# A change to a kernel

A Trainium2 kernel in raw Bass. Each change is traced through the code before it is run; then its result is given, and at the end why.

## The inputs

From the reference program:

~~~python
D_MODEL = 1024
BATCH = 1
SEQ = 128
DEPTH = 2
DEC_BATCH = 1
DEC_SEQ = 128
PAST_LEN = 128
GRID_W = 64
HEAD_DIM = 64
W_GROUP = D_MODEL // 4
H_GDN = W_GROUP // HEAD_DIM
H_RET = W_GROUP // HEAD_DIM
H_NAT = W_GROUP // HEAD_DIM
SC_WIDTH = W_GROUP
GDN_CONV = 3
SC_CONV = 3
CHUNK = 64
WIN_ROWS = 8
WIN_COLS = 16
QBLOCK = 128
ROPE_BASE = 10000.0
N_GROUPS = 4
EXPERTS_PER_GROUP = 8
N_EXPERTS = N_GROUPS * EXPERTS_PER_GROUP
TOP_K = 2
EXPERT_FF = 256
EPS = 1e-6
IN_SIZES = (3 * W_GROUP, W_GROUP, 2 * H_GDN, 2 * H_GDN, 3 * W_GROUP, W_GROUP, 3 * W_GROUP, 3 * SC_WIDTH)
IN_WIDTH = 3 * W_GROUP + W_GROUP + 4 * H_GDN + 4 * W_GROUP + 3 * W_GROUP + 3 * SC_WIDTH
kernel_name = 'hybrid_diffusion_parallel_heads_step'
~~~

The reference program's inputs, by name, type and shape:

~~~text
x_prompt: float32 [1, 128, 1024]
x_sample: float32 [1, 128, 1024]
state_gdn: float32 [1, 2, 2, 4, 64, 64]
state_ret: float32 [1, 2, 2, 4, 64, 64]
cache_nat_k: float32 [1, 2, 128, 4, 64]
cache_nat_v: float32 [1, 2, 128, 4, 64]
c: float32 [1, 1024]
c_ctx: float32 [1024]
ada_w: float32 [2, 1024, 6144]
ada_b: float32 [2, 6144]
norm_mix_w: float32 [2, 1024]
norm_ffn_w: float32 [2, 1024]
w_in: float32 [2, 1024, 3600]
gdn_conv_w: float32 [2, 3, 768]
gdn_a_log: float32 [2, 2, 4]
gdn_dt_bias: float32 [2, 2, 4]
gdn_norm_w: float32 [2, 64]
ret_gamma_logit: float32 [2, 2, 4]
nat_q_norm_w: float32 [2, 64]
nat_k_norm_w: float32 [2, 64]
nat_rpb: float32 [2, 4, 15, 31]
sc_conv_w: float32 [2, 3, 256]
w_out: float32 [2, 1024, 1024]
router_group_w: float32 [2, 1024, 4]
router_group_b: float32 [2, 4]
router_expert_w: float32 [2, 1024, 32]
router_expert_b: float32 [2, 32]
moe_w_gate: float32 [2, 32, 1024, 256]
moe_w_up: float32 [2, 32, 1024, 256]
moe_w_down: float32 [2, 32, 256, 1024]
~~~

## The kernel

This version passes the check below. Parts that the changes do not touch are left out, as marked.

~~~python
import math
from contextlib import ExitStack
import numpy as np
import concourse.bass as bass
from concourse import mybir
F32 = mybir.dt.float32
I32 = mybir.dt.int32
F32R = mybir.dt.float32r
ACT = mybir.ActivationFunctionType
ALU = mybir.AluOpType
AX = mybir.AxisListType
P = 128
D_MODEL, DEPTH = 1024, 2
KT = D_MODEL // P
NS = 2
TOK = NS * P
HEADS, HD = 4, 64
GRID_W, WIN_ROWS, WIN_COLS = 64, 8, 16
N_GROUPS, PER_GROUP, FF = 4, 8, 256
N_EXPERTS = N_GROUPS * PER_GROUP
QUAD, CAP = 4, 32
QUADS = N_EXPERTS // QUAD
GATE_UP, DOWN, DOWN_LAST = 0, 3, 2
PIECES = 2
PIECE_LANDINGS = {GATE_UP: 2 * QUADS, DOWN: QUADS, DOWN_LAST: 1}
ROUTER = N_GROUPS + N_EXPERTS
EPS = 1e-6
BIG = 1e30
QK_SCALE = HD ** -0.5
LEVELS = 7
RING, SLOT = 4, 6144
ADA_SLOTS, IN_SLOTS, OUT_SLOTS = 8, 5, 3
HEAD_SLOTS = ADA_SLOTS + IN_SLOTS + OUT_SLOTS
ADA_TILES = 6
ADA_FIRST = 3
ADA_UNITS = ADA_TILES * KT
def ada_piece(s, level):
    own = ADA_FIRST + (2 if s == 0 else 4)
    if level < 0:
        return own, 0, 2 * ADA_UNITS // 3
    if level == 0:
        return own, 2 * ADA_UNITS // 3, ADA_UNITS // 3
    if s == 0:
        return ADA_FIRST + 3, (level - 1) * (ADA_UNITS // 6), ADA_UNITS // 6
    return None, 0, 0
def inverse_count(s, level, g, transposed, lowest):
    per_group = 4 * (LEVELS - 1 - lowest) + 2
    if level == LEVELS - 1:
        return s * per_group + per_group - 1 + g
    return s * per_group + 4 * (level - lowest) + 2 * g + 1 + transposed
def slot_base(l, j):
    return l * (16 * HEAD_SLOTS // RING + 16 * PIECE_LANDINGS.get(j, 0))
def head_landed(l, n):
    return slot_base(l, n % RING) + 16 * (n // RING + 1)
def piece_landed(l, q, i):
    turns = {GATE_UP: 2 * (q + 1), DOWN: q + 1, DOWN_LAST: 1}[i]
    return slot_base(l, i) + 16 * HEAD_SLOTS // RING + 16 * turns
def ada_load(i):
    return i if i < ADA_FIRST else i + IN_SLOTS
def in_load(i):
    return ADA_FIRST + i
def out_load(i):
    return ADA_SLOTS + IN_SLOTS + i
TOKCOLS = 16 + 2 * HEADS * HD
OUT_TILES = (4, 2, 2)
assert HEAD_SLOTS % RING == 0 and QUAD * CAP == P and QUAD * SLOT == RING * SLOT
def layout(*parts):
    at, out = 0, {}
    for name, width in parts:
        out[name] = slice(at, at + width)
        at += width
    return out, at
CONST, CONST_W = layout(
# ... lines 74 to 77 left out
PARAM, PARAM_W = layout(
# ... lines 79 to 82 left out
ARENA, ARENA_W = layout(
# ... lines 84 to 86 left out
GROUP_W = 8 * 512
PER = dict(
# ... lines 89 to 102 left out
    ga_mm=16, ga_act=8, ga_dve=8, st_mm=8, st_act=8, silu=8, act_dve=8, tr_mm=8, act_t=8,
    d_mm=8, y_act=8, y_dve=8, sc_mm=8, piece_mm=PIECES * QUADS, y_mm=4,
)
def build_trunk(nc, src, dst):
    with ExitStack() as ctx:
        def sb(name, *shape):
            return ctx.enter_context(nc.sbuf_tensor(name, list(shape), F32))
        def two_types(name, *shape):
            with nc.sbuf_tensor(name, list(shape), F32) as plain:
                pass
            rounded = ctx.enter_context(nc.sbuf_tensor(name + "_r", list(shape), F32R))
            return plain, rounded
        with nc.sbuf_tensor("ring_all", [P, RING * SLOT], F32) as ring_all:
            pass
        ring, ring_r = zip(*(two_types(f"ring{j}", P, SLOT) for j in range(RING)))
        xT = sb("xT", P, KT, TOK)
        hT, hT_r = two_types("hT", P, KT, TOK)
# ... lines 120 to 146 left out
        most = ctx.enter_context(nc.sbuf_tensor("most", [P, 1], I32))
        ps = ctx.enter_context(nc.psum_tensor("ps", [P, 8, 512], F32))
        sem = {name: ctx.enter_context(nc.semaphore(name)) for name in PER}
        slot_in = [ctx.enter_context(nc.semaphore(f"slot_in{j}")) for j in range(RING)]
        const_in = ctx.enter_context(nc.semaphore("const_in"))
        cond_in = ctx.enter_context(nc.semaphore("cond_in"))
        cond_zero = ctx.enter_context(nc.semaphore("cond_zero"))
        cond_e = ctx.enter_context(nc.semaphore("cond_silu"))
        state_out = ctx.enter_context(nc.semaphore("state_out"))
        kv_out = ctx.enter_context(nc.semaphore("kv_out"))
        y_out = ctx.enter_context(nc.semaphore("y_out"))
        gen = {name: ctx.enter_context(nc.semaphore("gen_" + name))
               for name in ("go", "in", "gu", "silu", "act", "tr", "t")}
        chain_dve = ctx.enter_context(nc.semaphore("chain_dve"))
        chain_act = ctx.enter_context(nc.semaphore("chain_act"))
        def C(name):
            return const[:, CONST[name]]
        def Q(name):
            return param[:, PARAM[name]]
        def A(name):
            return arena[:, ARENA[name]]
        def bc(ap, *shape):
            return ap.broadcast_to([P, *shape])
# ... lines 170 to 186 left out
        def group(g, part):
            at = g0 + g * GROUP_W + part * 512
            return arena[:, at:at + 512].rearrange("p (h c) -> p h c", h=HEADS)
# ... lines 190 to 194 left out
        MOE, MOE_W = layout(
            ("norm2", 2048), ("ht", 2 * D_MODEL), ("sel", 2 * N_EXPERTS * CAP), ("selw", 2 * N_EXPERTS * CAP), ("xg", 2 * D_MODEL),
            ("sel_t", 2 * TOK), ("g_silu", FF), ("gat", FF), ("act_t", FF), ("ysb", D_MODEL),
            ("mask", 2 * N_EXPERTS), ("rank", 2 * N_EXPERTS), ("gen_t", 2 * TOK))
        assert MOE_W <= ARENA_W
        def M(name):
            return arena[:, MOE[name]]
        h_lo = hT_r[:]
        ph_hi, pw_hi = (arena_r[:, ARENA["gpad"]].rearrange("p (k t) -> p k t", k=KT),
                        [arena_r[:, at:at + 2048].rearrange("p (k n) -> p k n", k=KT) for at in (ARENA["norm"].start, ARENA["npad"].start)])
        ht = M("ht").rearrange("p (s n) -> p s n", s=2)
        sel, selw = (M(name).rearrange("p (s e c) -> p s e c", s=2, e=N_EXPERTS) for name in ("sel", "selw"))
        sel_cols, selw_cols = (M(name).rearrange("p (s n) -> p s n", s=2) for name in ("sel", "selw"))
        xg = M("xg").rearrange("p (b k c) -> p b k c", b=2, k=KT)
        sel_t = M("sel_t").rearrange("p (b t) -> p b t", b=2)
        g_silu, gat, act_t, ysb = M("g_silu"), M("gat"), M("act_t"), M("ysb")
        mask, rank = (M(name).rearrange("p (s e) -> p s e", s=2) for name in ("mask", "rank"))
        gen_t = M("gen_t").rearrange("p (k t) -> p k t", k=2)
        piece_at = {GATE_UP: slice(0, QUAD * 4096), DOWN: slice(QUAD * 4096, QUAD * SLOT)}
        def up_gate(e, k):
            slot = ring_all[:, piece_at[GATE_UP]].rearrange("p (e w k n) -> p e w k n", e=QUAD, w=2, k=KT)
            return slot[:, e, :, k, :]
        def down_rows(kk, e, half):
            slot = ring_all[:, piece_at[DOWN]].rearrange("p (e k h n) -> p e k h n", e=QUAD, k=2, h=2)
            return slot[:, e, kk, half, :]
        norm2 = arena[:, 0:2048]
        nat_s = norm[:, 0:1536]
        nat_t = A("raw")[:, 0:1536]
        ef = arena[:, ARENA["sb"].start:ARENA["sb"].start + 512].rearrange("p (h c) -> p h c", h=HEADS)
        eb = arena[:, ARENA["sb"].start + 512:ARENA["sb"].start + 1024].rearrange("p (h c) -> p h c", h=HEADS)
        qx = arena[:, ARENA["ub"].start:ARENA["ub"].start + 512].rearrange("p (d j c) -> p d j c", d=2, j=2)
        ret_a = norm[:, 0:1024].rearrange("p (s h c) -> p s h c", s=2, h=HEADS)
        ret_kd = norm[:, 1024:1536].rearrange("p (d n) -> p d n", d=2)
        upto = [C("upto_f"), C("upto_b")]
        after = [C("after_f"), C("after_b")]
        s_gdn = Q("s_gdn").rearrange("p (d j c) -> p d j c", d=2, j=2)
        s_ret = Q("s_ret").rearrange("p (d j c) -> p d j c", d=2, j=2)
        ck = Q("ck").rearrange("p (h c) -> p h c", h=HEADS)
        cv = Q("cv").rearrange("p (h c) -> p h c", h=HEADS)
        def bank(b, width=512):
            return ps[:, b, 0:width]
        def heads(ap):
            return ap.rearrange("p (h c) -> p h c", h=HEADS)
        def unit_slot(v):
            return 1 + v // 3, slice(v % 3 * 2 * P, (v % 3 + 1) * 2 * P)
        def tiles768(ap, cols):
            return ap.rearrange("p (k n) -> p k n", k=KT)[:, :, cols]
        def proj_bank(u):
            return (u + 2) % 8
        block = ctx.enter_context(nc.Block())
        def rise(layer, name, n):
            return layer * PER[name] + n
        class Links:
            def __init__(self):
                self.count = 0
            def next(self):
                self.count += 1
                return self.count
            def restart(self):
                self.count = 0
        @block.sync
        def _(sp):
            sp.dma_start(condT, src["condT"]).then_inc(cond_in, 16)
            def ring_in(n, what):
                rows, width = what
                sp.dma_start(ring[n % RING][:, 0:width], rows).then_inc(slot_in[n % RING], 16)
            loads = [None] * HEAD_SLOTS
            for i in range(ADA_SLOTS):
                loads[ada_load(i)] = ("ada_w", i, SLOT, "ada_mm", i + 1)
            for i in range(IN_SLOTS):
                loads[in_load(i)] = ("w_feat", i - 1, SLOT, "proj_mm", 3 * i + 3)
            loads[in_load(0)] = ("w_tok", None, KT * TOKCOLS, "proj_mm", 3)
            for i in range(OUT_SLOTS):
                loads[out_load(i)] = ("w_out", sum(OUT_TILES[:i]) * KT * P, OUT_TILES[i] * KT * P, "out_mm", i + 1)
            def head_slot(l, i):
                name, part, width, _, _ = loads[i]
                if name == "w_tok":
                    return src[name][l], width
                if name == "w_out":
                    return src[name][l][:, part:part + width], width
                return src[name][l, part], width
            def slot_free(l, i):
                if i < HEAD_SLOTS:
                    _, _, _, name, n = loads[i]
                    sp.wait_ge(sem[name], rise(l, name, n))
                else:
                    sp.wait_ge(sem["piece_mm"], rise(l, "piece_mm", i - HEAD_SLOTS + 1))
            gate_up_to = ring_all[:, piece_at[GATE_UP]].rearrange("p (e r) -> p e r", e=QUAD)
            down_to = ring_all[:, piece_at[DOWN]].rearrange("p (e r) -> p e r", e=QUAD)
            def gate_up_in(four, pair):
                e2 = slice(2 * pair, 2 * pair + 2)
                sp.dma_start(gate_up_to[:, e2, :], four[e2, :, 0:4096].rearrange("e p r -> p e r")).then_inc(slot_in[GATE_UP], 16)
            def down_in(four):
                sp.dma_start(down_to, four[:, :, 4096:SLOT].rearrange("e p r -> p e r")).then_inc(slot_in[DOWN], 16)
            def down_half_in(four, kk, piece):
                half = slice(kk * D_MODEL, (kk + 1) * D_MODEL)
                sp.dma_start(down_to[:, :, half], four[:, :, 4096:SLOT][:, :, half].rearrange("e p r -> p e r")).then_inc(slot_in[piece], 16)
            for l in range(DEPTH):
                for i in range(HEAD_SLOTS):
                    if i >= RING:
                        slot_free(l, i - RING)
                    elif l > 0:
                        slot_free(l - 1, HEAD_SLOTS + (QUADS - 1) * PIECES + int(piece_at[DOWN].start < (i + 1) * SLOT))
                    ring_in(i, head_slot(l, i))
                    if l == 0 and i == 0:
                        sp.dma_start(xT[:], src["xT"]).then_inc(const_in, 16)
                        sp.dma_start(const[:], src["const"]).then_inc(const_in, 16)
                    if i == RING - 1:
                        if l > 0:
                            sp.wait_ge(sem["layer_done"], l + 1)
                        sp.dma_start(param[:], src["param"][l]).then_inc(sem["param_dma"], 16)
                four = src["moe"][l, 0:QUAD]
                slot_free(l, HEAD_SLOTS - RING)
                slot_free(l, HEAD_SLOTS - RING + 1)
                gate_up_in(four, 0)
                slot_free(l, HEAD_SLOTS - RING + 2)
                gate_up_in(four, 1)
                slot_free(l, HEAD_SLOTS - RING + 3)
                down_in(four)
                for q in range(1, QUADS):
                    four = src["moe"][l, q * QUAD:(q + 1) * QUAD]
                    sp.wait_ge(sem["piece_mm"], rise(l, "piece_mm", PIECES * (q - 1) + 1))
                    gate_up_in(four, 0)
                    gate_up_in(four, 1)
                    sp.wait_ge(sem["piece_mm"], rise(l, "piece_mm", PIECES * q))
                    if q < QUADS - 1:
                        down_in(four)
                    else:
                        down_half_in(four, 0, DOWN)
                        down_half_in(four, 1, DOWN_LAST)
            sp.wait_ge(sem["layer_done"], DEPTH + 1)
            sp.dma_start(dst["yT"], xT[:]).then_inc(y_out, 16)
            sp.wait_ge(y_out, 16)
        @block.tensor
        def _(pe):
            mm = nc.tensor.matmul
            def in_slot(l, i):
                pe.wait_ge(slot_in[i % RING], head_landed(l, i))
            with pe.Fori(0, DEPTH) as l:
                pe.wait_ge(cond_e, 1)
                pe.wait_ge(sem["layer_done"], rise(l, "layer_done", 1))
                def ada(i, bank_in, units=range(ADA_UNITS)):
                    if units[0] == 0:
                        in_slot(l, ada_load(i))
                    slot = ring[ada_load(i) % RING][:]
                    for u in units:
                        m, k = divmod(u, KT)
                        lead = 2 * (ADA_TILES - 1 - m)
                        j = 32 * (k % 4)
                        last = mm(ps[j:j + 32, bank_in, 0:P], condp[:, k, lead:lead + 32], slot[:, k * 768 + m * P:k * 768 + (m + 1) * P],
                                  start=u < 4, stop=u >= ADA_UNITS - 4, tile_position=(0, j), skip_group_check=True)
                    if units[-1] == ADA_UNITS - 1:
                        last.then_inc(sem["ada_mm"], 1)
                def ada_transpose(i, bank_out):
                    pe.wait_ge(const_in, 32)
                    pe.wait_ge(sem["ada_row"], rise(l, "ada_row", i + 1))
                    mm(ps[:, bank_out, 0:2 * ADA_TILES], adarow[:], C("fold"),
                       start=True, stop=True).then_inc(sem["ada_tr"], 1)
                def norm_sum(squares, part, bank_in, tiles):
                    pe.wait_ge(sem["norm_sq"], rise(l, "norm_sq", part))
                    for k in tiles:
                        last = mm(bank(bank_in, TOK), C("ones"), squares[:, k * TOK:(k + 1) * TOK], start=k == 0, stop=k == KT - 1)
                    if tiles[-1] == KT - 1:
                        last.then_inc(sem["norm_mm"], 1)
# ... lines 359 to 371 left out
                pe.wait_ge(sem["h_dve"], rise(l, "h_dve", 1))
                slot = ring[in_load(0) % RING][:]
                in_slot(l, in_load(0))
                for s in range(NS):
                    for k in range(KT):
                        last = mm(bank(proj_bank(s)), hT[:, k, s * P:(s + 1) * P],
                                  slot[:, k * TOKCOLS + 16:(k + 1) * TOKCOLS], start=k == 0, stop=k == KT - 1)
                    last.then_inc(sem["proj_mm"], 1)
                for s in range(NS):
                    for k in range(KT):
                        last = mm(ps[:, proj_bank(2), 16 * s:16 * s + 16], hT[:, k, s * P:(s + 1) * P],
                                  slot[:, k * TOKCOLS:k * TOKCOLS + 16], start=k == 0, stop=k == KT - 1)
                last.then_inc(sem["proj_mm"], 1)
                free_of = {8: ("proj_dve", 1), 9: ("proj_dve", 2), 10: ("proj_dve", 3), 11: ("proj_act", 1),
# ... lines 386 to 478 left out
                def half_blocks(out, h, left, right):
                    for c in range(2):
                        part = slice(HD * c, HD * (c + 1))
                        last = mm(ps[part, out, h * P + HD * c:h * P + HD * (c + 1)], left[:, h, part], right[:, h, part],
                                  start=True, stop=True, tile_position=(0, HD * c), skip_group_check=True)
                    return last
                for s in range(NS):
# ... lines 486 to 592 left out
                    for j in range(2):
                        parts = [(group(g, 7)[:, 2 * j + i, :], group(g, 1)[:, 2 * j + i, :]) for g in range(2) for i in range(2)]
                        if s == 1:
                            parts += [(s_gdn[:, d, j, :], qdec[:, d, j, :]) for d in range(2)]
                        for n, (v, p) in enumerate(parts):
                            last = mm(ps[:, 6, j * P:(j + 1) * P], v, p, start=n == 0, stop=n == len(parts) - 1)
                    last.then_inc(sem["go_mm"], 1)
# ... lines 600 to 612 left out
                first = [sum(OUT_TILES[:i]) for i in range(OUT_SLOTS + 1)]
                for i, tiles in enumerate(OUT_TILES):
                    in_slot(l, out_load(i))
                    slot = ring[out_load(i) % RING][:]
                    for m in range(tiles):
                        f = first[i] + m
                        for k in range(KT):
                            at = (k * tiles + m) * P
                            last = mm(ps[:, f // 2, (f % 2) * TOK:(f % 2 + 1) * TOK], slot[:, at:at + P],
                                      hT[:, k, :], start=k == 0, stop=k == KT - 1)
                    last.then_inc(sem["out_mm"], 1)
# ... lines 624 to 634 left out
                for s in range(NS):
                    for half in range(2):
                        for k in range(4):
                            last = nc.tensor.transpose(ps[:, 2 + 2 * s + half, k * P:(k + 1) * P], hT[:, 4 * half + k, s * P:(s + 1) * P], ident)
                        last.then_inc(sem["ht_mm"], 1)
                pe.wait_ge(sem["route_oh"], rise(l, "route_oh", 1))
# ... lines 641 to 644 left out
                mm(ps[:, 1, 64:96], C("ones"), mask[:, 1], start=False, stop=True).then_inc(sem["rank_mm"], 1)
                def piece_here(q, i):
                    pe.wait_ge(slot_in[i], piece_landed(l, q, i))
                def gather(q):
                    pe.wait_ge(sem["sel"], rise(l, "sel", q // 2 + 1))
                    for half in range(2):
                        for k in range(4):
                            for s in range(NS):
                                at = (4 * half + k) * P
                                last = mm(ps[:, 5 + half, k * P:(k + 1) * P], ht[:, s, at:at + P], sel_cols[:, s, q * P:(q + 1) * P],
                                          start=s == 0, stop=s == 1)
                        last.then_inc(sem["ga_mm"], 1)
                def weights_turned(q):
                    pe.wait_ge(sem["selw"], rise(l, "selw", q // 2 + 1))
                    if q > 0:
                        pe.wait_ge(sem["st_act"], rise(l, "st_act", q))
                    for s in range(NS):
                        last = nc.tensor.transpose(ps[:, 7, TOK + s * P:TOK + (s + 1) * P], selw_cols[:, s, q * P:(q + 1) * P], ident)
                    last.then_inc(sem["st_mm"], 1)
                def gate_up(q):
                    pe.wait_ge(sem["ga_act"], rise(l, "ga_act", q + 1))
                    pe.wait_ge(sem["ga_dve"], rise(l, "ga_dve", q + 1))
                    piece_here(q, GATE_UP)
                    for k in range(KT):
                        for e in range(QUAD):
                            rows = slice(CAP * e, CAP * (e + 1))
                            last = mm(ps[rows, 4, :].rearrange("p (w n) -> p w n", w=2), xg[:, q % 2, k, rows], up_gate(e, k),
                                      start=k == 0, stop=k == KT - 1, tile_position=(0, CAP * e), skip_group_check=True)
                    last.then_inc(sem["piece_mm"], 1)
                def down(q):
                    for kk in range(2):
                        if kk == 0:
                            piece_here(q, DOWN)
                        elif q == QUADS - 1:
                            piece_here(q, DOWN_LAST)
                        for half in range(2):
                            for e in range(QUAD):
                                rows = slice(CAP * e, CAP * (e + 1))
                                last = mm(ps[rows, 5 + half, :], act_t[:, kk * P + CAP * e:kk * P + CAP * (e + 1)], down_rows(kk, e, half),
                                          start=kk == 0, stop=kk == 1, tile_position=(0, CAP * e), skip_group_check=True)
                            if kk == 1 and half == 0:
                                last.then_inc(sem["d_mm"], 1)
                    last.then_inc(sem["piece_mm"], 1)
                def scatter(q):
                    for f in range(KT):
# ... lines 690 to 694 left out
                        last = mm(ps[:, f // 2, (f % 2) * TOK:(f % 2 + 1) * TOK], ysb[:, f * P:(f + 1) * P], sel_t[:, q % 2, :],
                                  start=q == 0 and f % 2 == 0, stop=q == QUADS - 1, skip_group_check=True)
                        if q == QUADS - 1 and f % 2:
                            last.then_inc(sem["y_mm"], 1)
                    if q < QUADS - 1:
                        last.then_inc(sem["sc_mm"], 1)
                pe.wait_ge(const_in, 32)
                pe.wait_ge(sem["flag"], rise(l, "flag", 1))
                fullest = pe.value_load(most[0:1, 0:1], min_val=0, max_val=TOK)
                with pe.If(fullest < CAP + 1):
                    pe.wait_ge(sem["ht_act"], rise(l, "ht_act", 4))
                    gather(0)
                    weights_turned(0)
                    for q in range(QUADS):
                        gate_up(q)
                        if q < QUADS - 1:
                            gather(q + 1)
                            weights_turned(q + 1)
                        pe.wait_ge(sem["act_dve"], rise(l, "act_dve", q + 1))
                        pe.wait_ge(sem["st_act"], rise(l, "st_act", min(q + 2, QUADS)))
                        for kk in range(2):
                            last = nc.tensor.transpose(ps[:, 7, kk * P:(kk + 1) * P], gat[:, kk * P:(kk + 1) * P], ident)
                        last.then_inc(sem["tr_mm"], 1)
                        pe.wait_ge(sem["act_t"], rise(l, "act_t", q + 1))
                        if q < QUADS - 1:
                            pe.wait_ge(sem["ga_act"], rise(l, "ga_act", q + 2))
                            pe.wait_ge(sem["ga_dve"], rise(l, "ga_dve", q + 2))
                        down(q)
                        scatter(q)
                    pe.sem_inc(sem["sc_mm"], 1)
                with pe.Else():
                    pe.wait_ge(sem["ht_act"], rise(l, "ht_act", 4))
                    pe.wait_ge(sem["selw"], rise(l, "selw", 4))
                    for q in range(QUADS - 1):
                        for i in (GATE_UP, DOWN):
                            piece_here(q, i)
                            pe.sem_inc(sem["piece_mm"], 1)
                    for i in (GATE_UP, DOWN, DOWN_LAST):
                        piece_here(QUADS - 1, i)
                    pe.sem_inc(gen["go"], 1)
                    for b in range(4):
                        mm(bank(b), C("zeros"), const[:, 0:512], start=True, stop=True, skip_group_check=True)
                    w_gu = ring[0][:, 0:4096].rearrange("p (w k n) -> p k w n", w=2, k=KT)
                    w_d = ring[0][:, 4096:6144].rearrange("p (k n) -> p k n", k=2)
                    with pe.Fori(0, N_EXPERTS) as e:
                        pe.wait_ge(gen["in"], 16)
                        pe.sem_clear(gen["in"])
                        for s in range(NS):
                            for k in range(KT):
                                last = mm(bank(4 + s).rearrange("p (w n) -> p w n", w=2), hT[:, k, s * P:(s + 1) * P], w_gu[:, k],
# ... lines 745 to 747 left out
                        for s in range(NS):
                            for kk in range(2):
                                last = nc.tensor.transpose(ps[:, 7, kk * TOK + s * P:kk * TOK + (s + 1) * P],
                                                           xg[:, s, kk, :], ident)
                        last.then_inc(gen["tr"], 1)
                        pe.wait_ge(gen["t"], e + 1)
                        for f in range(KT):
                            for kk in range(2):
                                last = mm(ps[:, f // 2, (f % 2) * TOK:(f % 2 + 1) * TOK], w_d[:, kk, f * P:(f + 1) * P], gen_t[:, kk, :],
                                          start=False, stop=True, skip_group_check=True)
                        last.then_inc(gen["go"], 1)
                    pe.wait_ge(gen["go"], N_EXPERTS + 1)
                    for name in gen:
                        pe.sem_clear(gen[name])
                    pe.sem_inc(sem["piece_mm"], PIECES)
                    for name in ("ga_mm", "st_mm", "tr_mm", "d_mm", "sc_mm", "y_mm"):
                        pe.sem_inc(sem[name], PER[name])
        @block.scalar
        def _(act):
# ... lines 767 to 771 left out
            with act.Fori(0, DEPTH) as l:
# ... lines 773 to 775 left out
                def square_sums():
                    at = 0
                    for i, tiles in enumerate(OUT_TILES):
                        act.wait_ge(sem["res_dve"], rise(l, "res_dve", i + 1))
                        go(norm2[:, at * TOK:(at + tiles) * TOK], xT[:, at:at + tiles, :].rearrange("p k t -> p (k t)"),
                           ACT.Square).then_inc(sem["norm_sq"], 1)
                        at += tiles
                def inverse_rms(n):
                    act.wait_ge(sem["norm_mm"], rise(l, "norm_mm", n))
                    go(rstd[:], bank(1 if n == 1 else 5, TOK), ACT.Ln, bias=EPS, scale=1.0 / D_MODEL).then_inc(chain_act, 1)
                    act.wait_ge(chain_act, links.next())
                    go(rstd[:], rstd[:], ACT.Exp, scale=-0.5).then_inc(sem["norm_rs"], 1)
                def modulate(n):
                    act.wait_ge(sem["h_scaled"], rise(l, "h_scaled", n + 1))
                    which, sh = (0, 0) if n == 1 else (1, 24)
                    for k in range(4):
                        for s in range(NS):
                            t = hT[:, k, s * P:(s + 1) * P]
                            last = go(t, t, ACT.Identity, bias=adaT[:, sh + k, s:s + 1], scale=scale1[:, which, k, s:s + 1])
                    last.then_inc(sem["h_act"], 1)
                def ada_rows(i, bank_in):
                    act.wait_ge(sem["ada_mm"], rise(l, "ada_mm", i + 1))
                    if i > 0:
                        act.wait_ge(sem["ada_tr"], rise(l, "ada_tr", i))
                    go(adarow[:], ps[:, bank_in, 0:P], ACT.Copy).then_inc(sem["ada_row"], 1)
# ... lines 801 to 808 left out
                def unit_high(v):
                    i, cols = unit_slot(v)
                    if v % 3 == 0:
                        n = in_load(i)
                        act.wait_ge(slot_in[n % RING], head_landed(l, n))
                    if v > 1:
                        act.wait_ge(sem["proj_mm"], rise(l, "proj_mm", v + 2))
                    go(pw_hi[v % 2], tiles768(ring[in_load(i) % RING][:], cols), ACT.Copy).then_inc(sem["p_hi"], 1)
                def copy_unit(u, out, how=ACT.Copy):
                    act.wait_ge(sem["proj_mm"], rise(l, "proj_mm", u + 1))
                    go(out, bank(proj_bank(u)), how).then_inc(sem["proj_act"], 1)
# ... lines 820 to 898 left out
                for s in range(NS):
# ... lines 900 to 913 left out
                    for b in range(1, LEVELS):
                        for g in range(2):
                            act.wait_ge(sem["inv_dmm"], rise(l, "inv_dmm", (s * LEVELS + b) * 2 + g + 1))
                            go(group(g, 5).rearrange("p h c -> p (h c)"), bank(2 + g), ACT.Copy).then_inc(sem["inv_dev"], 1)
                        if s == 0 and b == LEVELS - 1:
                            ada_rows(ADA_FIRST + 3, 6)
                act.wait_ge(sem["go_dve"], rise(l, "go_dve", 2))
# ... lines 921 to 938 left out
                links.restart()
                def gathered(q):
                    act.wait_ge(sem["ga_mm"], rise(l, "ga_mm", 2 * q + 1))
                    go(xg[:, q % 2, 0:4, :].rearrange("p k c -> p (k c)"), bank(5), ACT.Copy).then_inc(sem["ga_act"], 1)
                    act.wait_ge(sem["st_mm"], rise(l, "st_mm", q + 1))
                    go(sel_t[:, q % 2, :], ps[:, 7, TOK:2 * TOK], ACT.Copy).then_inc(sem["st_act"], 1)
                act.wait_ge(const_in, 32)
                act.wait_ge(sem["flag"], rise(l, "flag", 1))
                fullest = act.value_load(most[0:1, 0:1], min_val=0, max_val=TOK)
                with act.If(fullest < CAP + 1):
                    gathered(0)
                    for q in range(QUADS):
                        act.wait_ge(sem["piece_mm"], rise(l, "piece_mm", PIECES * q + 1))
                        go(g_silu, bank(4, FF), ACT.Silu).then_inc(sem["silu"], 1)
                        if q < QUADS - 1:
                            gathered(q + 1)
                        act.wait_ge(sem["d_mm"], rise(l, "d_mm", q + 1))
                        if q > 0:
                            act.wait_ge(sem["sc_mm"], rise(l, "sc_mm", q))
                        go(ysb[:, 0:512], bank(5), ACT.Copy).then_inc(sem["y_act"], 1)
                with act.Else():
                    with act.Fori(0, N_EXPERTS) as e:
                        act.wait_ge(gen["go"], e + 1)
                        act.dma_start(ring[0][:], src["moe"].rearrange("l e p n -> (l e) p n")[bass.ds(l * N_EXPERTS + e, 1)].rearrange("o p n -> (o p) n"))\
                           .then_inc(gen["in"], 16)
                        for s in range(NS):
                            act.wait_ge(gen["gu"], e * 2 + (s + 1))
                            go(xg[:, s, 2:4, :].rearrange("p k c -> p (k c)"), bank(4 + s, FF), ACT.Silu).then_inc(gen["silu"], 1)
                    for name in ("ga_act", "st_act", "silu", "y_act"):
                        act.sem_inc(sem[name], PER[name])
        @block.vector
        def _(dve):
            V = nc.vector
# ... lines 972 to 974 left out
            with dve.Fori(0, DEPTH) as l:
# ... lines 976 to 981 left out
                def ada_columns(i, bank_out):
                    dve.wait_ge(sem["ada_tr"], rise(l, "ada_tr", i + 1))
                    m = slice(ADA_TILES * i, ADA_TILES * (i + 1))
                    tt(adaT[:, m, :], ps[:, bank_out, 0:2 * ADA_TILES].rearrange("p (m s) -> p m s", s=NS),
                       bc(Q("ada_b")[:, m].unsqueeze(2), ADA_TILES, NS), ALU.add).then_inc(sem["ada_dve"], 1)
                def norm_scale(n, at, name):
                    return stt(scale1[:, n], adaT[:, at:at + KT, :], 1.0, bc(Q(name).unsqueeze(2), KT, NS), ALU.add, ALU.mult)
                def modulate(n):
                    dve.wait_ge(sem["norm_rs"], rise(l, "norm_rs", n))
                    if n == 1:
# ... lines 992 to 995 left out
                        norm_scale(0, 8, "norm_mix").then_inc(sem["h_scaled"], 1)
                    else:
                        for half in range(2):
                            k4 = slice(4 * half, 4 * half + 4)
                            tt(hT[:, k4, :], xT[:, k4, :], bc(rstd[:].unsqueeze(1), 4, TOK), ALU.mult).then_inc(sem["h_scaled"], 1)
                    dve.wait_ge(sem["h_scaled"], rise(l, "h_scaled", 2 * n))
                    which, sh = (0, 0) if n == 1 else (1, 24)
                    for k in range(4, KT):
                        for s in range(NS):
# ... lines 1005 to 1025 left out
                def unit_low(v):
                    dve.wait_ge(sem["p_hi"], rise(l, "p_hi", v + 1))
                    i, cols = unit_slot(v)
                    tt(tiles768(ring_r[in_load(i) % RING][:], cols), tiles768(ring[in_load(i) % RING][:], cols), pw_hi[v % 2],
                       ALU.subtract).then_inc(sem["p_lo"], 1)
                def conv_tap(tap, out, inp, taps, tiles):
                    for m in range(tiles):
                        k = taps[:, 3 * m + tap:3 * m + tap + 1]
                        t = inp[:, m, :, tap:tap + P]
                        o = out(m)
                        last = ts(o, t, k, None, ALU.mult) if tap == 0 else stt(o, t, k, o, ALU.mult, ALU.add)
                    return last
# ... lines 1038 to 1136 left out
                def states(out, first):
                    for i in range(2):
                        lo = slice(64 * i, 64 * i + 64)
                        last = copy(out[lo], ps[lo, first:first + 2, :].rearrange("p d (j n) -> p d j n", j=2)[:, :, :, 192 * i:192 * i + HD])
                    return last
# ... lines 1142 to 1232 left out
                def residual(gate, tiles):
                    for f in tiles:
                        for s in range(NS):
                            t = xT[:, f, s * P:(s + 1) * P]
                            last = stt(t, ps[:, f // 2, (f % 2) * TOK + s * P:(f % 2) * TOK + (s + 1) * P],
                                       adaT[:, gate + f, s:s + 1], t, ALU.mult, ALU.add)
                    return last
# ... lines 1240 to 1270 left out
                dve.wait_ge(chain_dve, links.next())
                for n, (m, oh) in enumerate(((m1, oh1), (m2, oh2))):
                    V.tensor_reduce(m, els, AX.X, ALU.max).then_inc(chain_dve, 1)
                    dve.wait_ge(chain_dve, links.next())
# ... lines 1275 to 1282 left out
                    if n == 0:
                        stt(els, oh1, -BIG, els, ALU.mult, ALU.add).then_inc(chain_dve, 1)
                        dve.wait_ge(chain_dve, links.next())
                tt(e2, m2, m1, ALU.subtract).then_inc(sem["route_d2"], 1)
                tt(c8, oh1, oh2, ALU.add).then_inc(chain_dve, 1)
                dve.wait_ge(chain_dve, links.next())
# ... lines 1289 to 1295 left out
                dve.wait_ge(sem["route_exp2"], rise(l, "route_exp2", 1))
                ts(tw, e2, 1.0, None, ALU.add).then_inc(chain_dve, 1)
                dve.wait_ge(chain_dve, links.next())
                V.reciprocal(tw, tw).then_inc(chain_dve, 1)
                dve.wait_ge(chain_dve, links.next())
                tt(tw, tw, gw, ALU.mult).then_inc(chain_dve, 1)
                dve.wait_ge(chain_dve, links.next())
                tt(e2, e2, tw, ALU.mult).then_inc(chain_dve, 1)
                dve.wait_ge(chain_dve, links.next())
                tt(oh1, oh1, bc(tw.unsqueeze(2), 2, PER_GROUP), ALU.mult)
                tt(oh2, oh2, bc(e2.unsqueeze(2), 2, PER_GROUP), ALU.mult).then_inc(chain_dve, 1)
                dve.wait_ge(chain_dve, links.next())
                tt(c8, oh1, oh2, ALU.add).then_inc(chain_dve, 1)
# ... lines 1309 to 1317 left out
                for g in range(N_GROUPS):
                    eight = slice(g * PER_GROUP, (g + 1) * PER_GROUP)
                    if g == N_GROUPS - 1:
                        dve.wait_ge(sem["flag"], rise(l, "flag", 1))
                    tt(sel[:, :, eight, :], bc(C("cross_f")[:, 0:CAP].unsqueeze(1).unsqueeze(1), 2, PER_GROUP, CAP),
                       bc(rank[:, :, eight].unsqueeze(3), 2, PER_GROUP, CAP), ALU.is_equal).then_inc(sem["sel"], 1)
                def gathered(q):
                    dve.wait_ge(sem["ga_mm"], rise(l, "ga_mm", 2 * q + 2))
                    copy(xg[:, q % 2, 4:8, :].rearrange("p k c -> p (k c)"), bank(6)).then_inc(sem["ga_dve"], 1)
                fullest = dve.value_load(most[0:1, 0:1], min_val=0, max_val=TOK)
                with dve.If(fullest < CAP + 1):
                    gathered(0)
                    for q in range(QUADS):
                        dve.wait_ge(sem["silu"], rise(l, "silu", q + 1))
                        tt(gat, ps[:, 4, FF:2 * FF], g_silu, ALU.mult).then_inc(sem["act_dve"], 1)
                        if q < QUADS - 1:
                            gathered(q + 1)
                        dve.wait_ge(sem["tr_mm"], rise(l, "tr_mm", q + 1))
                        copy(act_t, bank(7, FF)).then_inc(sem["act_t"], 1)
                        dve.wait_ge(sem["piece_mm"], rise(l, "piece_mm", PIECES * (q + 1)))
                        if q > 0:
                            dve.wait_ge(sem["sc_mm"], rise(l, "sc_mm", q))
                        copy(ysb[:, 512:1024], bank(6)).then_inc(sem["y_dve"], 1)
                with dve.Else():
                    with dve.Fori(0, N_EXPERTS) as e:
                        for s in range(NS):
                            dve.wait_ge(gen["silu"], e * 2 + (s + 1))
                            stt(xg[:, s, 0:2, :].rearrange("p k c -> p (k c)"), ps[:, 4 + s, FF:2 * FF], comb_flat[:, bass.ds(e + s * N_EXPERTS, 1)],
                                xg[:, s, 2:4, :].rearrange("p k c -> p (k c)"), ALU.mult, ALU.mult).then_inc(gen["act"], 1)
                        dve.wait_ge(gen["tr"], e + 1)
                        copy(gen_t.rearrange("p k t -> p (k t)"), bank(7)).then_inc(gen["t"], 1)
# ... lines 1349 to 1355 left out
        def _(pool):
            G = nc.gpsimd
# ... lines 1358 to 1427 left out
def constants():
# ... lines 1429 to 1431 left out
    def put(name, a):
        c[:, CONST[name]] = a
# ... lines 1434 to 1441 left out
    half = HD // 4
# ... lines 1443 to 1455 left out
    put("colmask", np.tile(np.where(inside, 0.0, -BIG), (P // GRID_W, 1)))
# ... lines 1457 to 1466 left out
def kernel(x_prompt, x_sample, state_gdn, state_ret, cache_nat_k, cache_nat_v, c, c_ctx,
# ... lines 1468 to 1473 left out
    A = np.asarray
    def feat(a):
        a = A(a)
        return np.swapaxes(a.reshape(*a.shape[:-1], -1, P), -1, -2)
    def rows(a):
        a = A(a)
        return np.moveaxis(a.reshape(*a.shape[:-2], -1, P, a.shape[-1]), -3, -2)
# ... lines 1481 to 1497 left out
    moe = np.concatenate([rows(moe_w_gate).reshape(DEPTH, N_EXPERTS, P, -1), rows(moe_w_up).reshape(DEPTH, N_EXPERTS, P, -1),
                          rows(moe_w_down).reshape(DEPTH, N_EXPERTS, P, -1)], -1)
    par = np.zeros((DEPTH, P, PARAM_W), np.float32)
    def put(name, a):
        par[:, :, PARAM[name]] = a
    def everywhere(a):
        return np.broadcast_to(A(a).reshape(DEPTH, 1, -1), (DEPTH, P, A(a)[0].size))
    def pair(a):
        return np.concatenate([A(a), A(a)], 1)[:, :, None]
    put("norm_mix", feat(norm_mix_w))
# ... lines 1508 to 1544 left out
    src = {n: nc.dram_tensor(f"in_{n}", list(a.shape), F32, kind="ExternalInput").ap() for n, a in arrays.items()}
    outs = dict(yT=(P, KT, TOK), nkT=(DEPTH, P, 2, P), nv=(DEPTH, P, 2, 2, HD), s_ret=(DEPTH, P, 4 * HD), s_gdn=(DEPTH, P, 4 * HD))
    dst = {n: nc.dram_tensor(f"out_{n}", list(shape), F32, kind="ExternalOutput").ap() for n, shape in outs.items()}
# ... lines 1548 to 1550 left out
    def state(a):
        return np.asarray(a).reshape(DEPTH, 2, HD, 2, 2, HD).transpose(0, 3, 4, 1, 2, 5).reshape(1, DEPTH, 2, HEADS, HD, HD)
# ... lines 1553 to 1557 left out
~~~

## The check

Each version is built for the chip and then run in the instruction-level simulator with its race detector on. The run must end, and the outputs must be finite and agree with the reference within bounds. A version can fail by a data race, a semaphore race, a deadlock, NaN or inf, wrong values, a read of memory that it has not written, or a refusal by the build. The simulator fills memory that was never written with NaN and refuses most reads of bytes that still belong to an earlier tile.

## Change 1, to the kernel above

~~~diff
--- before.py
+++ after.py
@@ -20,9 +20,10 @@
 N_EXPERTS = N_GROUPS * PER_GROUP
 QUAD, CAP = 4, 32
 QUADS = N_EXPERTS // QUAD
-GATE_UP, DOWN, DOWN_LAST = 0, 3, 2
-PIECES = 2
-PIECE_LANDINGS = {GATE_UP: 2 * QUADS, DOWN: QUADS, DOWN_LAST: 1}
+GATE, UP, DOWN, DOWN_LAST = 0, 1, 3, 2
+PIECES = 3
+PIECE_LANDINGS = {GATE: QUADS, UP: QUADS, DOWN: QUADS, DOWN_LAST: 1}
+PIECE_W = QUAD * 2048
 ROUTER = N_GROUPS + N_EXPERTS
 EPS = 1e-6
 BIG = 1e30
@@ -49,11 +50,11 @@
         return s * per_group + per_group - 1 + g
     return s * per_group + 4 * (level - lowest) + 2 * g + 1 + transposed
 def slot_base(l, j):
-    return l * (16 * HEAD_SLOTS // RING + 16 * PIECE_LANDINGS.get(j, 0))
+    return l * (16 * HEAD_SLOTS // RING + 16 * PIECE_LANDINGS[j])
 def head_landed(l, n):
     return slot_base(l, n % RING) + 16 * (n // RING + 1)
 def piece_landed(l, q, i):
-    turns = {GATE_UP: 2 * (q + 1), DOWN: q + 1, DOWN_LAST: 1}[i]
+    turns = 1 if i == DOWN_LAST else q + 1
     return slot_base(l, i) + 16 * HEAD_SLOTS // RING + 16 * turns
 def ada_load(i):
     return i if i < ADA_FIRST else i + IN_SLOTS
@@ -210,13 +211,11 @@
         g_silu, gat, act_t, ysb = M("g_silu"), M("gat"), M("act_t"), M("ysb")
         mask, rank = (M(name).rearrange("p (s e) -> p s e", s=2) for name in ("mask", "rank"))
         gen_t = M("gen_t").rearrange("p (k t) -> p k t", k=2)
-        piece_at = {GATE_UP: slice(0, QUAD * 4096), DOWN: slice(QUAD * 4096, QUAD * SLOT)}
-        def up_gate(e, k):
-            slot = ring_all[:, piece_at[GATE_UP]].rearrange("p (e w k n) -> p e w k n", e=QUAD, w=2, k=KT)
-            return slot[:, e, :, k, :]
+        piece = [ring_all[:, i * PIECE_W:(i + 1) * PIECE_W].rearrange("p (e r) -> p e r", e=QUAD) for i in range(PIECES)]
+        def gate_rows(w, e, k):
+            return piece[w][:, e, k * FF:(k + 1) * FF]
         def down_rows(kk, e, half):
-            slot = ring_all[:, piece_at[DOWN]].rearrange("p (e k h n) -> p e k h n", e=QUAD, k=2, h=2)
-            return slot[:, e, kk, half, :]
+            return piece[2][:, e, kk * D_MODEL + half * 512:kk * D_MODEL + (half + 1) * 512]
         norm2 = arena[:, 0:2048]
         nat_s = norm[:, 0:1536]
         nat_t = A("raw")[:, 0:1536]
@@ -279,22 +278,17 @@
                     sp.wait_ge(sem[name], rise(l, name, n))
                 else:
                     sp.wait_ge(sem["piece_mm"], rise(l, "piece_mm", i - HEAD_SLOTS + 1))
-            gate_up_to = ring_all[:, piece_at[GATE_UP]].rearrange("p (e r) -> p e r", e=QUAD)
-            down_to = ring_all[:, piece_at[DOWN]].rearrange("p (e r) -> p e r", e=QUAD)
-            def gate_up_in(four, pair):
-                e2 = slice(2 * pair, 2 * pair + 2)
-                sp.dma_start(gate_up_to[:, e2, :], four[e2, :, 0:4096].rearrange("e p r -> p e r")).then_inc(slot_in[GATE_UP], 16)
-            def down_in(four):
-                sp.dma_start(down_to, four[:, :, 4096:SLOT].rearrange("e p r -> p e r")).then_inc(slot_in[DOWN], 16)
-            def down_half_in(four, kk, piece):
+            def piece_in(i, four, landed):
+                sp.dma_start(piece[i], four[:, :, i * 2048:(i + 1) * 2048].rearrange("e p r -> p e r")).then_inc(slot_in[landed], 16)
+            def down_half_in(kk, four, landed):
                 half = slice(kk * D_MODEL, (kk + 1) * D_MODEL)
-                sp.dma_start(down_to[:, :, half], four[:, :, 4096:SLOT][:, :, half].rearrange("e p r -> p e r")).then_inc(slot_in[piece], 16)
+                sp.dma_start(piece[2][:, :, half], four[:, :, 4096:SLOT][:, :, half].rearrange("e p r -> p e r")).then_inc(slot_in[landed], 16)
             for l in range(DEPTH):
                 for i in range(HEAD_SLOTS):
                     if i >= RING:
                         slot_free(l, i - RING)
                     elif l > 0:
-                        slot_free(l - 1, HEAD_SLOTS + (QUADS - 1) * PIECES + int(piece_at[DOWN].start < (i + 1) * SLOT))
+                        slot_free(l - 1, HEAD_SLOTS + (QUADS - 1) * PIECES + min(((i + 1) * SLOT - 1) // PIECE_W, PIECES - 1))
                     ring_in(i, head_slot(l, i))
                     if l == 0 and i == 0:
                         sp.dma_start(xT[:], src["xT"]).then_inc(const_in, 16)
@@ -303,25 +297,19 @@
                         if l > 0:
                             sp.wait_ge(sem["layer_done"], l + 1)
                         sp.dma_start(param[:], src["param"][l]).then_inc(sem["param_dma"], 16)
-                four = src["moe"][l, 0:QUAD]
-                slot_free(l, HEAD_SLOTS - RING)
-                slot_free(l, HEAD_SLOTS - RING + 1)
-                gate_up_in(four, 0)
-                slot_free(l, HEAD_SLOTS - RING + 2)
-                gate_up_in(four, 1)
-                slot_free(l, HEAD_SLOTS - RING + 3)
-                down_in(four)
-                for q in range(1, QUADS):
+                for q in range(QUADS):
                     four = src["moe"][l, q * QUAD:(q + 1) * QUAD]
-                    sp.wait_ge(sem["piece_mm"], rise(l, "piece_mm", PIECES * (q - 1) + 1))
-                    gate_up_in(four, 0)
-                    gate_up_in(four, 1)
-                    sp.wait_ge(sem["piece_mm"], rise(l, "piece_mm", PIECES * q))
-                    if q < QUADS - 1:
-                        down_in(four)
-                    else:
-                        down_half_in(four, 0, DOWN)
-                        down_half_in(four, 1, DOWN_LAST)
+                    for i, landed in enumerate((GATE, UP, DOWN)):
+                        if q == 0:
+                            for j in range(i * PIECE_W // SLOT, ((i + 1) * PIECE_W - 1) // SLOT + 1):
+                                slot_free(l, HEAD_SLOTS - RING + j)
+                        else:
+                            sp.wait_ge(sem["piece_mm"], rise(l, "piece_mm", PIECES * (q - 1) + i + 1))
+                        if q == QUADS - 1 and landed == DOWN:
+                            down_half_in(0, four, DOWN)
+                            down_half_in(1, four, DOWN_LAST)
+                        else:
+                            piece_in(i, four, landed)
             sp.wait_ge(sem["layer_done"], DEPTH + 1)
             sp.dma_start(dst["yT"], xT[:]).then_inc(y_out, 16)
             sp.wait_ge(y_out, 16)
@@ -664,13 +652,14 @@
                 def gate_up(q):
                     pe.wait_ge(sem["ga_act"], rise(l, "ga_act", q + 1))
                     pe.wait_ge(sem["ga_dve"], rise(l, "ga_dve", q + 1))
-                    piece_here(q, GATE_UP)
-                    for k in range(KT):
-                        for e in range(QUAD):
-                            rows = slice(CAP * e, CAP * (e + 1))
-                            last = mm(ps[rows, 4, :].rearrange("p (w n) -> p w n", w=2), xg[:, q % 2, k, rows], up_gate(e, k),
-                                      start=k == 0, stop=k == KT - 1, tile_position=(0, CAP * e), skip_group_check=True)
-                    last.then_inc(sem["piece_mm"], 1)
+                    for w, landed in enumerate((GATE, UP)):
+                        piece_here(q, landed)
+                        for k in range(KT):
+                            for e in range(QUAD):
+                                rows = slice(CAP * e, CAP * (e + 1))
+                                last = mm(ps[rows, 4, w * FF:(w + 1) * FF], xg[:, q % 2, k, rows], gate_rows(w, e, k),
+                                          start=k == 0, stop=k == KT - 1, tile_position=(0, CAP * e), skip_group_check=True)
+                        last.then_inc(sem["piece_mm"], 1)
                 def down(q):
                     for kk in range(2):
                         if kk == 0:
@@ -726,10 +715,10 @@
                     pe.wait_ge(sem["ht_act"], rise(l, "ht_act", 4))
                     pe.wait_ge(sem["selw"], rise(l, "selw", 4))
                     for q in range(QUADS - 1):
-                        for i in (GATE_UP, DOWN):
+                        for i in (GATE, UP, DOWN):
                             piece_here(q, i)
                             pe.sem_inc(sem["piece_mm"], 1)
-                    for i in (GATE_UP, DOWN, DOWN_LAST):
+                    for i in (GATE, UP, DOWN, DOWN_LAST):
                         piece_here(QUADS - 1, i)
                     pe.sem_inc(gen["go"], 1)
                     for b in range(4):
@@ -948,7 +937,7 @@
                 with act.If(fullest < CAP + 1):
                     gathered(0)
                     for q in range(QUADS):
-                        act.wait_ge(sem["piece_mm"], rise(l, "piece_mm", PIECES * q + 1))
+                        act.wait_ge(sem["piece_mm"], rise(l, "piece_mm", PIECES * q + 2))
                         go(g_silu, bank(4, FF), ACT.Silu).then_inc(sem["silu"], 1)
                         if q < QUADS - 1:
                             gathered(q + 1)
~~~

### Trace

1. The hunks in order.
 - Constants: GATE, UP, DOWN, DOWN_LAST = 0, 1, 3, 2; PIECES 2 to 3; PIECE_LANDINGS has four keys; PIECE_W = 4 * 2048 = 8192.
 - `slot_base`, `piece_landed`: new counts for `slot_in[0..3]`.
 - Views: `piece[0..2]` over `ring_all`; `gate_rows` replaces `up_gate`; `down_rows` is re-indexed.
 - SP: `piece_in`, `down_half_in`, the next layer's `slot_free` index, and one q loop.
 - PE `gate_up`: gate matmuls, then up matmuls, into halves of PSUM bank 4, with one `piece_mm` increment each.
 - PE Else: three landings and increments per q.
 - ACT: the Silu wait becomes PIECES * q + 2.

2. Layout. `moe` concatenates gate, up and down rows, so one expert's 6144 columns are gate 0:2048, up 2048:4096, down 4096:6144. `piece_in(i, ...)` takes `i * 2048:(i + 1) * 2048` of four experts as [128, 4, 2048] and writes `piece[i]`, [128, 4, 2048]. Three pieces of 8192 columns fill 24576 = 4 * 6144, exactly the ring. `gate_rows(w, e, k)` reads columns k * 256 to (k + 1) * 256 of expert e: k = 0 gives 0:256, k = 7 gives 1792:2048, within the k-major rows. `down_rows` reads kk * 1024 + half * 512, width 512; kk = 1, half = 1 gives 1536:2048. The old "k h n" view names the same elements. Every read name has its writer.

3. Are landings counted correctly across layers? Head loads give each slot semaphore 16 * 16 / 4 = 64 a layer.
 - `slot_in[0]`: eight GATE landings, 128, total 192.
 - `slot_in[1]`: eight UP landings, total 192.
 - `slot_in[3]`: seven `piece_in` plus one half at q = 7, total 192.
 - `slot_in[2]`: one DOWN_LAST, total 80.

 `slot_base(1, j)` gives 192, 192, 80, 192. `piece_landed(0, 0, UP)` = 64 + 16 = 80; q = 3 gives 128; q = 7 gives 192. All keys 0 to 3 exist, so `PIECE_LANDINGS[j]` cannot miss. ACT's `unit_high` goes through `head_landed`, so slot 1's larger base reaches it.

4. Can two DMAs share a slot semaphore in flight? The Trainium skill's page on DMA warns that two in-flight DMAs on one semaphore let a wait pass early. GATE of q + 1 is issued after `piece_mm` reaches 3q + 1, raised by the gate matmuls of q, which follow `piece_here(q, GATE)`. UP waits for 3q + 2 and DOWN for 3q + 3, each likewise behind its landing. At q = 7 the two down halves use `slot_in[3]` and `slot_in[2]`, and PE waits for DOWN_LAST before kk = 1. The old pair of DMAs on `slot_in[0]` has become one DMA each on two semaphores. Each has at most one outstanding.

5. Entry at q = 0, which replaces the removed `slot_free` calls. Piece 0: j from 0 to 8191 // 6144 = 1, heads 12 and 13. Piece 1: j from 1 to 16383 // 6144 = 2, heads 13 and 14. Piece 2: j from 2 to 24575 // 6144 = 3, heads 14 and 15. These are exactly the slots overlapped. The semaphores raised, 0, 1 and 3, last carried heads 12, 13 and 15, all covered; DOWN_LAST's slot 2 carried head 14, covered too. `ada_mm` and `out_mm` rise on matmuls issued after the landing waits, so those increments are ordered.

6. Exit to the next layer. `slot_free(l - 1, 16 + 21 + x)` waits for `piece_mm` 22 + x, with x = min(((i + 1) * 6144 - 1) // 8192, 2). For i = 0: 6143 // 8192 = 0, wait 22. For i = 1: 12287 // 8192 = 1, wait 23. For i = 2: 18431 // 8192 = 2, wait 24. For i = 3: 24. Slot 0 lies in piece 0; slot 1 spans pieces 0 and 1; slot 2 spans 1 and 2; slot 3 lies in 2. The last piece touched is released last, so each overwrite is ordered after its readers. `slot_in[2]` of the next layer follows DOWN_LAST through 24.

7. `piece_mm` per layer is PER = PIECES * QUADS = 24. Fast path: two in `gate_up`, one in `down`, 3 * 8 = 24. Else: 7 * 3 = 21, then `pe.sem_inc(sem["piece_mm"], PIECES)` gives 24. In Else, SP's q = 7 waits are 19, 20 and 21, all met inside the loop. The four waits of q = 7 then pass before `gen["go"]` rises, so ACT's DMA into `ring[0]` follows the landed pieces. The next layer's head 0 wants 22, reached only after the final increment, after the expert loop. No cycle appears.

8. Do bank 4's two groups hurt each other? Gate writes columns 0:256, start at k = 0, stop at k = 7, for all four row quadrants. Only then does up start at 256:512. The Trainium skill's PSUM page says `first_mm` clears bits over the bank and quadrant, not data, and that a later matmul without it would overwrite. The gate sums are complete and no further gate matmul follows in this q, so their data remains. Both groups stay in one bank; out is [32, 256] and the moving operand is [128, 256], under 512 columns.

9. Readers of bank 4. Silu waits for 3q + 2: q = 0 gives 2, q = 7 gives 23, the up matmuls' increment. Had the wait stayed at + 1, ACT could read while up was being written in the same bank; at + 2 PE has finished, since the Trainium skill states that matmuls complete in program order. DVE reads 256:512 after `silu`. `gate_up(q + 1)` follows PE's wait on `act_dve` q + 1, which follows both reads.

10. Other users: DVE's `PIECES * (q + 1)` becomes 3(q + 1), the down increment, so the copy of bank 6 stays behind `down`. ACT's bank 5 copy uses `d_mm`, unchanged. No printed line keeps `GATE_UP`, `piece_at` or `up_gate`. Lines inside `scatter` are left out but the diff does not alter them. The name `piece` is not reassigned in the printed SP function, so the closures find the list.

11. Forecast: every count, wait and view agrees for both layers and both branches. The riskiest new access is ACT's read of bank 4 after the split matmul groups; `rise(l, "piece_mm", PIECES * q + 2)` closes it. A pass is expected.

Verdict before the run: it passes the check (chance of passing: 92 in 100).

### Result

The version passed the check. It also gave the right result on a Trainium2 chip.

## Why change 1 passed

A near version failed with a data race:

~~~text
PsumBankConflict: PSUM bank conflict (core 0): Activation READ(ps) and the earlier PE WRITE(ps) both use PSUM bank 4, partitions 0-31, and nothing orders them: the earlier instruction is PE instruction #1846 and engine Activation is only synchronized with PE instructions through #1837.
Prior Instruction I-2627 :  PE Matmult out=[dt.float32@ps_set+2304:[[4096, 32], [1, 256]]] in=[dt.float32@ring_all_set+8704:[[24576, 128], [1, 256]], dt.float32@arena_set+8448:[[16416, 128], [1, 32]]] start_tensor_calc=False stop_tensor_calc=False tile_size=(128, 32) tile_position=(0, 0) 
[cut]
~~~

From that version to this one:

~~~diff
--- before.py
+++ after.py
@@ -938,5 +938,5 @@
                     gathered(0)
                     for q in range(QUADS):
-                        act.wait_ge(sem["piece_mm"], rise(l, "piece_mm", PIECES * q + 1))
+                        act.wait_ge(sem["piece_mm"], rise(l, "piece_mm", PIECES * q + 2))
                         go(g_silu, bank(4, FF), ACT.Silu).then_inc(sem["silu"], 1)
                         if q < QUADS - 1:
@@ -1319,5 +1319,4 @@
                     for q in range(QUADS):
                         dve.wait_ge(sem["silu"], rise(l, "silu", q + 1))
-                        dve.wait_ge(sem["piece_mm"], rise(l, "piece_mm", PIECES * q + 2))
                         tt(gat, ps[:, 4, FF:2 * FF], g_silu, ALU.mult).then_inc(sem["act_dve"], 1)
                         if q < QUADS - 1:
~~~

The split of `gate_up` leaves bank 4 with two runs of matmuls per q: gate into columns 0:256, then up into 256:512, each ending in one `piece_mm` increment. Silu reads only `bank(4, FF)`, the gate half, yet PE is still writing the same bank and the same partitions while up runs. The place most easily broken is therefore ACT's wait.

`rise(l, "piece_mm", PIECES * q + 2)` holds Silu until the last up matmul of q. That rests on the PSUM page's rule that two engines must be kept apart by bank and quadrant, not by address, and on matmuls completing in program order.

The near version waited for `PIECES * q + 1`, the gate's increment. Its message names an Activation READ and a PE WRITE in bank 4, partitions 0-31; the write's output is 256 wide at `ps_set+2304`, which is 4 * 512 + 256, the up half. ACT was synchronized only through PE instruction #1837, before #1846. DVE's wait for + 2 there came too late to protect ACT's read. In the passing version DVE needs no such wait, since `silu` already follows the up matmuls.

The trace in hindsight. Step 9 decided it: it names the early Silu wait as the danger and + 2 as the closing value, which the near version's message confirms. Step 8's account of the two groups agrees with the correct values. Step 4's "Each has at most one outstanding" holds at q = 7 too, since the halves go to `slot_in[3]` and `slot_in[2]`. Steps 3 and 7 recount: 64 + 128 = 192, 64 + 16 = 80, 3 * 8 = 24, 21 + 3 = 24. Step 10 rests lightly on `scatter`, partly left out. The pass settles the simulator's view of the Silu wait; the chip run separately gave the right result. Which branch of `If` those runs took is not printed.

To carry over. When one group of matmuls is split into two that fill different columns of one PSUM bank, check that each reader on another engine waits for the last of them to write that bank and quadrant, even if it reads only the columns finished first, or that PE waits for that read before it starts the second group.
